# A change to a kernel

A Trainium2 kernel in Tile. Each change is traced through the code before it is run; then its result is given, and at the end why.

## The inputs

From the reference program:

~~~python
D_MODEL = 1024
BATCH = 1
SEQ = 512
DEPTH = 1
D_BRANCH = 512
N_BRANCHES = 3
EPS = 1e-6
GMLP_CHUNK = 128
GMLP_GROUPS = 4
GMLP_GDIM = D_BRANCH // GMLP_GROUPS
GLA_HEADS = 4
GLA_DK = D_BRANCH // 2 // GLA_HEADS
GLA_DV = D_BRANCH // GLA_HEADS
GLA_GATE_RANK = 16
GLA_GATE_TAU = 16.0
GLA_CHUNK = 64
DSA_HEADS = 4
DSA_HDIM = D_BRANCH // DSA_HEADS
DSA_IDX_HEADS = 4
DSA_IDX_DIM = 64
DSA_QBLOCK = 128
DSA_TOPK_MAX = 256
N_BUCKETS = 32
MAX_DISTANCE = 128
N_GROUPS = 4
EXPERTS_PER_GROUP = 4
N_EXPERTS = N_GROUPS * EXPERTS_PER_GROUP
D_EXPERT = 256
TOPK_IN_GROUP = 2
IN_SIZES = (
    D_BRANCH, D_BRANCH,
    GLA_HEADS * GLA_DK, GLA_HEADS * GLA_DK,
    GLA_HEADS * GLA_DV, GLA_HEADS * GLA_DV,
    GLA_GATE_RANK,
    DSA_HEADS * DSA_HDIM, DSA_HEADS * DSA_HDIM, DSA_HEADS * DSA_HDIM,
    DSA_IDX_HEADS * DSA_IDX_DIM, DSA_IDX_DIM, DSA_IDX_HEADS,
    N_BRANCHES * D_MODEL,
)
N_IN = sum(IN_SIZES)
N_META = 16
BLOCK_Q = 128
META_PAD = BLOCK_Q - N_META
def setup_inputs(seed=0):
    out = dict(first_inputs(seed))
    for name, value in second_inputs(seed + 1).items():
        if name != "x":
            out[name + "_2"] = value
    return out
def setup_inputs(seed=0):
    import zlib
    import numpy as np
    out = dict(_drawn_inputs(seed))
    spreads = {}
    factors = {'gmlp_ln_g': 4.503,
     'gmlp_ln_b': 22.964,
     'gmlp_b_s': 2.959,
     'gla_b_gate': 6.052,
     'gla_norm_g': 3.163,
     'dsa_qnorm_g': 8.0,
     'dsa_knorm_g': 8.0,
     'b_branch_gate': 4.775,
     'b_group': 51.369,
     'b_router': 44.499,
     'b_forget_2': 4.888,
     'g_ffn2_post_2': 3.684,
     'rel_bias': 4.629}
    for name, (base, spread) in spreads.items():
        noise = np.random.default_rng([zlib.crc32(name.encode()), seed]).standard_normal(out[name].shape)
        drawn = base * np.exp(spread * noise) if base else spread * noise
        out[name] = __import__('jax').numpy.asarray(drawn.astype(out[name].dtype))
    for name, factor in factors.items():
        out[name] = (out[name] * factor).astype(out[name].dtype)
    return out
~~~

## The kernel

This version passes the check below. Parts that the changes do not touch are left out, as marked.

~~~python
import math
from contextlib import ExitStack
import numpy as np
import concourse.bass as bass
import concourse.tile as tile
from concourse import mybir
from concourse._compat import with_exitstack
import concourse._compat as _compat
def _quiet(msg, *args, **kwargs):
    pass
_compat.warn_once_per_call_stack = _quiet
try:
    _compat.log.warn_once_per_call_stack = _quiet
    bass.log.warn_once_per_call_stack = _quiet
except Exception:
    pass
F32 = mybir.dt.float32
F32R = mybir.dt.float32r
I32 = mybir.dt.int32
AF = mybir.ActivationFunctionType
OP = mybir.AluOpType
AX = mybir.AxisListType
S = 512
D = 1024
KT = 8
EPS = 1e-6
NMETA = 16
L2 = S + NMETA
FF = 2816
FT = FF // 128
VEC = {}
def _vec_layout():
    pos = 0
    for name, n in (
        ("c", 8), ("b_mod", 48), ("g_norm1", 8), ("g_norm2", 8), ("gla_norm_g", 1),
        ("dsa_qnorm_g", 1), ("dsa_knorm_g", 1), ("b_branch_gate", 24),
        ("g_ffn1_pre_2", 8), ("g_ffn1_post_2", 8), ("g_mix_pre_2", 8), ("g_mix_post_2", 8),
        ("g_ffn2_pre_2", 8), ("g_ffn2_post_2", 8), ("conv_w_2", 12),
    ):
        VEC[name] = (pos, n)
        pos += n
    return pos
NVEC = _vec_layout()
def _fm(w):
    k, n = w.shape
    return w.reshape(k // 128, 128, n // 128, 128).transpose(2, 1, 0, 3).reshape(n // 128, 128, k)
def _tm(w):
    k = w.shape[0]
    return w.reshape(k // 256, 2, 128, 512).transpose(0, 2, 1, 3).reshape(k // 256, 128, 1024)
def _t5_buckets(n):
    d = np.arange(n)
    large = 16 + (np.log(np.maximum(d, 16).astype(np.float32) / np.float32(16))
                  / np.float32(math.log(8.0)) * np.float32(16)).astype(np.int32)
    return np.where(d < 16, d, np.minimum(large, 31))
# ... lines 55 to 109 left out
        w = f[f"w_ffn{i}_in_2"][0].reshape(8, 128, 2, FT, 128)
        o[f"wf{i}"] = np.ascontiguousarray(w.transpose(3, 2, 1, 0, 4).reshape(2 * FT, 128, 1024))
        w = f[f"w_ffn{i}_out_2"][0]
        o[f"wo{i}"] = np.ascontiguousarray(
            w.reshape(FT, 128, 8, 128).transpose(2, 1, 0, 3).reshape(8, 128, FF))
    q, k, v, fg, cb, cc, ci, ga, gc = np.split(
        f["w_in_2"][0], np.cumsum([512, 512, 512, 8, 512, 512, 512, 1024]).tolist(), axis=1)
    fp = np.zeros((D, 128), np.float32)
    fp[:, :8] = fg
    parts = [_fm(fp), _fm(q), _fm(k), _tm(v)]
    cc, ci, cb = _fm(cc), _fm(ci), _fm(cb)
    for j in range(4):
        parts += [cc[j:j + 1], ci[j:j + 1], cb[j:j + 1]]
    for b, g in ((f["w_conv_branch_2"][0], gc), (f["w_attn_branch_2"][0], ga)):
        b = b.reshape(4, 128, 4, 2, 128).transpose(2, 1, 3, 0, 4).reshape(4, 128, 1024)
        g = _fm(g)
        for j in range(4):
            parts.append(b[j:j + 1])
            parts.append(g[2 * j:2 * j + 2])
    parts.append(_fm(f["w_out_2"][0]))
    o["wb"] = np.concatenate(parts, 0)
    o["meta"] = np.ascontiguousarray(f["meta_tokens_2"].T.reshape(8, 128, NMETA).transpose(1, 0, 2))
    o["b_forget"] = f["b_forget_2"].reshape(8, 1)
    o["cm"], o["lv"] = _consts()
    return o
def _consts():
    cm = np.zeros((128, 4, 128), np.float32)
    p = np.arange(128)
    cm[p, 0, p] = 1.0
    cm[p, 1, 127 - p] = 1.0
    cm[:, 2, :] = (p[None, :] >= p[:, None])
    cm[:, 3, :] = np.where(p[None, :] <= p[:, None], 0.0, -1e30)
    lv = np.zeros((128, 8, 128), np.float32)
    for i in range(7):
        h = 64 >> i
        s, t = p[:, None] // h, p[None, :] // h
        lv[:, i, :] = ((s % 2 == 0) & (t == s + 1))
    lv[p, 7, p] = 1
    return cm, lv
AHEAD = 250
BEHIND = 600
FETCH = 600
SPLIT = 100
NEG = -3.0e38
TAKEN = -3.4e38
@with_exitstack
def kernel_body(ctx: ExitStack, tc: tile.TileContext, A, out, dbg=None):
    nc = tc.nc
    ve, sc, te, gp, sy = nc.vector, nc.scalar, nc.tensor, nc.gpsimd, nc.sync
    cst = ctx.enter_context(tc.tile_pool(name="cst", bufs=1))
    wst = ctx.enter_context(tc.tile_pool(name="wst", bufs=3))
    psp = ctx.enter_context(tc.tile_pool(name="psp", bufs=4, space=bass.MemoryType.PSUM))
    drp = ctx.enter_context(tc.tile_pool(name="drp", bufs=1, space=bass.MemoryType.DRAM))
    def acc():
        return psp.tile([128, 512], F32, tag="acc", name="acc")
    def aux():
        return psp.tile([128, 512], F32, tag="aux", name="aux", bufs=3)
    def dump(name, ap):
        if dbg is not None and name in dbg:
            sy.dma_start(dbg[name], ap)
    vec = cst.tile([128, NVEC + 5], F32, name="vec")
    sy.dma_start(vec, A["vec"])
    def V(name, i=0, n=1):
        p = VEC[name][0]
        return vec[:, p + i:p + i + n]
    cm = cst.tile([128, 4, 128], F32, name="cm")
    sy.dma_start(cm, A["cm"])
    ident, anti, upper, caus = (cm[:, i, :] for i in range(4))
    io4 = vec[:, NVEC:NVEC + 4]
    slot = vec[:, NVEC + 4:NVEC + 5]
    ones_d = cst.tile([128, 1], F32, name="ones_d")
    ve.memset(ones_d, 1.0 / D)
    ones_h = cst.tile([128, 1], F32, name="ones_h")
    ve.memset(ones_h, 1.0 / 128)
    ones_1 = cst.tile([128, 128], F32, name="ones_1")
    ve.memset(ones_1, 1.0)
    background = []
    def wload(src, n=1024):
        for _ in range(2):
            if background:
                background.pop(0)()
        with tc.high_priority(offset=AHEAD):
            raw = wst.tile([128, 1024], F32, tag="raw", name="raw", bufs=4)
            sy.dma_start(raw[:, :n], src)
            hi = wst.tile([128, 1024], F32R, tag="whi", name="whi")
            sc.activation(hi[:, :n], raw[:, :n], AF.Copy)
            lo = wst.tile([128, 1024], F32R, tag="wlo", name="wlo")
            ve.tensor_tensor(lo[:, :n], raw[:, :n], hi[:, :n].bitcast(F32), OP.subtract)
        return hi, lo
    def split(hi, lo, src):
        sc.activation(hi, src, AF.Copy)
        ve.tensor_tensor(lo, src, hi.bitcast(F32), OP.subtract)
    def mm3(ps, wh, wl, xh, xl, first, last):
        te.matmul(ps, wh, xh, start=first, stop=False)
        te.matmul(ps, wh, xl, start=False, stop=False)
        te.matmul(ps, wl, xh, start=False, stop=last)
    def lin_fm(src, xh, xl, k0=0, kt=KT):
        wh, wl = wload(src)
        ps = acc()
        for k in range(kt):
            c = slice((k0 + k) * 128, (k0 + k + 1) * 128)
            mm3(ps, wh[:, c], wl[:, c], xh[:, k, :], xl[:, k, :], k == 0, k == kt - 1)
        return ps
    def lin_tm(srcs, xh, xl):
        pss = [acc() for _ in range(4)]
        n = 2 * len(srcs)
        for i, src in enumerate(srcs):
            wh, wl = wload(src)
            for j in range(2):
                k = 2 * i + j
                c = slice(j * 512, (j + 1) * 512)
                for t in range(4):
                    r = slice(t * 128, (t + 1) * 128)
                    te.matmul(pss[t], xh[:, k, r], wh[:, c], start=k == 0, stop=False)
                    te.matmul(pss[t], xl[:, k, r], wh[:, c], start=False, stop=False)
                    te.matmul(pss[t], xh[:, k, r], wl[:, c], start=False, stop=k == n - 1)
        return pss
    wa = A["wa"]
    wpos = [0]
    def wnext(n=1, arr=None):
        arr = wa if arr is None else arr
        p = wpos[0]
        wpos[0] += n
        return arr[p] if n == 1 else [arr[p + i] for i in range(n)]
    res = ctx.enter_context(tc.tile_pool(name="res", bufs=1))
    wk = ctx.enter_context(tc.tile_pool(name="wk", bufs=4))
    b1x = ExitStack()
    b1 = b1x.enter_context(tc.tile_pool(name="b1", bufs=1))
    def rtile(name):
        return res.tile([128, KT, L2], F32, name=name, tag="x")[:, :, NMETA:]
    def w(n=512):
        return wk.tile([128, L2], F32, tag="w", name="w")[:, :n]
    def wd(n=512):
        return wk.tile([128, L2], F32, tag="wd", name="wd", bufs=4)[:, :n]
    def small(n, tag, bufs=2):
        return wk.tile([128, n], F32, tag=tag, name=tag, bufs=bufs)
    def s8(name, dt=F32):
        return b1.tile([128, 4, 512], dt, tag="s8", name=name, bufs=10)
    cact = cst.tile([128, 8], F32, name="cact")
# ... lines 249 to 251 left out
    mod = cst.tile([128, 48], F32, name="mod")
    def modulation(macc, i):
        for k in range(8):
            raw = wst.tile([128, 1024], F32, tag="raw", name="raw", bufs=4)
            sy.dma_start(raw, A["wmod"][i, k])
            if k == 0:
                ve.tensor_scalar(macc, raw, cact[:, k:k + 1], None, OP.mult)
            else:
                ve.scalar_tensor_tensor(macc, raw, cact[:, k:k + 1], macc, OP.mult, OP.add)
        ps = aux()
        for j in range(8):
            te.matmul(ps[:, j:j + 1], macc[:, j * 128:(j + 1) * 128], ones_1[:, 0:1], start=True, stop=True)
        ve.tensor_tensor(mod[:, i * 8:(i + 1) * 8], ps[:, :8], V("b_mod", i * 8, 8), OP.add)
    xt = rtile("xt")
    sy.dma_start(xt, A["xT"])
    def rsqrt_cols(dst, st, n, eps=EPS):
        x = small(16, "rq_x")[:, :n]
        t = small(16, "rq_t")[:, :n]
        ve.tensor_scalar(x, st, eps, None, OP.add)
        ve.tensor_scalar(t.bitcast(I32), x.bitcast(I32), 1, None, OP.logical_shift_right)
        ve.tensor_scalar(dst.bitcast(I32), t.bitcast(I32), -1.0, float(0x5F3759DF), OP.mult, OP.add)
        for _ in range(3):
            ve.tensor_tensor(t, dst, dst, OP.mult)
            ve.scalar_tensor_tensor(t, t, -0.5, x, OP.mult, OP.mult)
            ve.scalar_tensor_tensor(dst, t, 1.5, dst, OP.add, OP.mult)
    def sq_sum(st, src, col, first, last, w=w):
        sq = w()
        sc.activation(sq, src, AF.Square)
        for t in range(4):
            te.matmul(st[:, t:t + 1], sq[:, t * 128:(t + 1) * 128], col, start=first and t == 0,
                      stop=last and t == 3)
    def spread(cols, w=w):
        dg = w()
        for t in range(4):
            ve.tensor_scalar(dg[:, t * 128:(t + 1) * 128], ident, cols[:, t:t + 1], None, OP.mult)
        ps = aux()
        te.matmul(ps, ones_1, dg, start=True, stop=True)
        return ps
    def stat():
        return psp.tile([128, 16], F32, tag="st", name="st", bufs=1)
    hh = b1.tile([128, KT, S], F32R, name="hh", tag="hh")
    hl = b1.tile([128, KT, S], F32R, name="hl", tag="hl")
    def mod_norm(xt, hh, hl, g, sh, scl, each=None):
# ... lines 295 to 300 left out
        av = cst.tile([128, 8], F32, name="av" + g)
# ... lines 302 to 309 left out
    for i in (1, 0):
        modulation(b1.tile([128, 1024], F32, tag="t4a", name="macc"), i)
# ... lines 312 to 319 left out
    iw = b1.tile([128, 4, 4], F32, name="iw")
    pw = aux()
    for t in range(4):
        te.matmul(pw[:, t * 4:t * 4 + 4], misc[96:100, t * 128:(t + 1) * 128], ident[96:100, 96:100],
                  start=True, stop=True)
    ve.tensor_copy(iw, pw[:, :16].rearrange("p (a b) -> p a b", a=4))
    gw2 = wd(256)
# ... lines 327 to 329 left out
    lgate = b1.tile([128, 4, 256], F32, tag="t4b", name="lgate")
    for t in range(4):
        pz = aux()
        te.matmul(pz[:, :256], misc[64:80, t * 128:(t + 1) * 128], gw2[64:80, :], start=True, stop=True)
        ve.tensor_tensor(lgate[:, t, :], pz[:, :256], gbg, OP.add)
    rb = cst.tile([32, 4], F32, name="rb")
# ... lines 336 to 338 left out
    pl = aux()
    te.matmul(pl[0:4, :384], rb, bkt[0:32, 0:384], start=True, stop=True)
    line = w()
    ve.tensor_copy(line[0:4, 0:384], pl[0:4, :384])
    linedr = drp.tile([4, 384], F32, name="linedr")
    sy.dma_start(linedr, line[0:4, 0:384])
    dtp = b1.tile([128, 4, 256], F32, tag="t4a", name="dtp")
    for h in range(4):
# ... lines 347 to 349 left out
        pd = aux()
        te.matmul(pd[:, :256], anti, hank[:, 0:256], start=True, stop=True)
        ve.tensor_copy(dtp[:, h, :], pd[:, :256])
    masks = [caus]
    for i in range(1, 4):
        n = (i + 1) * 128
        score = b1.tile([128, 512], F32, tag="mk", name="score", bufs=3)
        for h in range(4):
            b = 64 * (h % 2)
            pr = aux()
            te.matmul(pr[:, :n], iq[b:b + 64, h // 2, i * 128:n], ik[b:b + 64, :n], start=True, stop=True)
            r = wd()
            sc.activation(r[:, :n], pr[:, :n], AF.Relu)
            if h == 0:
                ve.tensor_scalar(score[:, :n], r[:, :n], iw[:, i, h:h + 1], None, OP.mult)
            else:
                ve.scalar_tensor_tensor(score[:, :n], r[:, :n], iw[:, i, h:h + 1], score[:, :n],
                                        OP.mult, OP.add)
        gp.affine_select(out=score[:, i * 128:n], in_=score[:, i * 128:n], compare_op=OP.is_ge,
                         fill=NEG, base=0, pattern=[[-1, 128]], channel_multiplier=1)
        m8 = small(8, "m8")
        with tc.high_priority(offset=-BEHIND):
            for _ in range(16):
                ve.max(out=m8, in_=score[:, :n])
# ... lines 374 to 395 left out
    for i in range(4):
        n = (i + 1) * 128
        py = psp.tile([128, 512], F32, tag="st", name="py", bufs=1)
        for h in range(4):
            pl = aux()
            te.matmul(pl[:, :n], q8[:, h, i * 128:n], k8[:, h, :n], start=True, stop=True)
            lg = wd()
            ve.scalar_tensor_tensor(lg[:, :n], pl[:, :n], 128 ** -0.5, masks[i][:, :n], OP.mult, OP.add)
            a = max(n - 256, 0)
            ve.tensor_tensor(lg[:, a:n], lg[:, a:n], dtp[:, h, 256 - (n - a):], OP.add)
            mx = small(1, "mx")
            ve.tensor_reduce(mx, lg[:, :n], AX.X, OP.max, negate=True)
            sm = small(1, "sm")
            sc.activation(lg[:, :n], lg[:, :n], AF.Exp, bias=mx, accum_out=sm)
# ... lines 410 to 421 left out
    def bg_piece(i, n, k):
        raw, macc = bg[:, k % 3, :], bg[:, 3, :]
        sy.dma_start(raw, A["wmod"][i, k][:, n * 512:(n + 1) * 512])
        if k == 0:
            ve.tensor_scalar(macc, raw, cact[:, k:k + 1], None, OP.mult)
        else:
            ve.scalar_tensor_tensor(macc, raw, cact[:, k:k + 1], macc, OP.mult, OP.add)
        if k == 7:
            ps = aux()
            for j in range(4):
                te.matmul(ps[:, j:j + 1], macc[:, j * 128:(j + 1) * 128], ones_1[:, 0:1], start=True, stop=True)
            m = i * 8 + n * 4
            ve.tensor_tensor(mod[:, m:m + 4], ps[:, :4], V("b_mod", m, 4), OP.add)
    for i in (2, 4, 3, 5):
        for n in range(2):
            for k in range(8):
                background.append(lambda i=i, n=n, k=k: bg_piece(i, n, k))
    def gelu2(dst, ps):
        t = w()
        sc.activation(t, ps, AF.Square)
        ve.tensor_scalar(t, t, 0.044715, 1.0, OP.mult, OP.add)
        ve.tensor_tensor(t, t, ps, OP.mult)
        sc.activation(t, t, AF.Tanh, scale=math.sqrt(2.0 / math.pi))
        ve.scalar_tensor_tensor(dst, t, 1.0, ps, OP.add, OP.mult)
# ... lines 446 to 454 left out
    rc = small(16, "rc")
    rsqrt_cols(rc[:, 0:4], mv.rearrange("p (t two) -> p t two", two=2)[:, :, 1], 4, 4 * EPS)
    gl = s8("gl")
    sy.dma_start(gl[:, 0, :], A["gmlp_ln"][0:1, :].to_broadcast([128, 512]))
# ... lines 459 to 469 left out
    for g in range(4):
        ps = aux()
        for c in range(4):
            te.matmul(ps[:, c * 128:(c + 1) * 128], uv[:, 4 + c, g * 128:(g + 1) * 128],
                      gl[:, 3, g * 128:(g + 1) * 128], start=True, stop=True)
        y = w()
        ve.tensor_tensor(y.rearrange("p (c t) -> p c t", c=4), ps.rearrange("p (c t) -> p c t", c=4),
# ... lines 477 to 479 left out
    lv = cst.tile([128, 8, 128], mybir.dt.uint8, name="lv")
    lvf = wst.tile([128, 1024], F32, tag="raw", name="lvf", bufs=4)
# ... lines 482 to 484 left out
    for i in range(4):
        ps = lin_fm(wnext(), hh, hl)
        sc.activation(gqk[:, i, :], ps, AF.Copy, scale=0.125 if i < 2 else 1.0)
    sr = s8("sr")
    for i in range(4):
# ... lines 490 to 496 left out
    bbh = cst.tile([128, 24], F32, name="bbh")
    ve.tensor_scalar(bbh, V("b_branch_gate", 0, 24), 0.5, None, OP.mult)
    merged = rtile("merged")
    def branch(n, yh, yl, fin=None):
        for j in range(4):
            bh, bl = wload(wnext())
            for i in range(2):
# ... lines 504 to 506 left out
                sc.activation(th, pg, AF.Tanh, bias=bbh[:, n * 8 + m:n * 8 + m + 1], scale=0.5)
                pu = acc()
                for k in range(4):
                    c = slice((i * 4 + k) * 128, (i * 4 + k + 1) * 128)
                    mm3(pu, bh[:, c], bl[:, c], yh[:, k, :], yl[:, k, :], k == 0, k == 3)
                if n == 0:
                    ve.scalar_tensor_tensor(merged[:, m, :], th, 1.0, pu, OP.add, OP.mult)
                else:
                    ve.scalar_tensor_tensor(th, th, 1.0, pu, OP.add, OP.mult)
                    ve.tensor_tensor(merged[:, m, :], merged[:, m, :], th, OP.add)
# ... lines 517 to 527 left out
    for ti in range(2):
        ps = aux()
        for c in range(4):
            te.matmul(ps[:, c * 128:(c + 1) * 128], lgate[:, c, ti * 128:(ti + 1) * 128], upper,
                      start=True, stop=True)
        sc.activation(bcum[:, ti, :], ps, AF.Copy)
    T16 = 1.0 / 16
    kt = b1.tile([128, 4, 256], F32, tag="t4b", name="kt")
    eb = b1.tile([128, 2, 4], F32, name="eb")
    am = s8("am")
    gp.memset(am, 0.0)
    for ti in range(2):
# ... lines 540 to 555 left out
        for lev in range(8):
            if lev < 7:
                h = 64 >> lev
                z = wd()
                z4, b4, q4, k4 = (t.rearrange("p (n two h) -> p n two h", two=2, h=h) for t in (z, b, q, k))
                mid = b4[:, :, 0, h - 1:h].to_broadcast([128, 256 // h, h])
                ve.tensor_tensor(z4[:, :, 0, :], mid, b4[:, :, 0, :], OP.subtract)
# ... lines 563 to 566 left out
                zk = zq = z
            else:
                zk, zq = k, q
            for hd in range(2):
                r = slice(64 * hd, 64 * hd + 64)
                ps = aux()
                for c in range(4):
                    cc = slice(c * 128, (c + 1) * 128)
                    te.matmul(ps[:, cc], zk[r, cc], zq[r, cc], start=True, stop=True)
                ve.copy_predicated(am[:, 2 * ti + hd, :].rearrange("p (c t) -> p c t", c=4),
                                   lv[:, lev, None, :].to_broadcast([128, 4, 128]),
                                   ps.rearrange("p (c t) -> p c t", c=4))
    states = [None]
    for c in range(3):
        ps = aux()
        for hd in range(4):
            te.matmul(ps[64 * (hd % 2):64 * (hd % 2) + 64, (hd // 2) * 128:(hd // 2 + 1) * 128],
                      kt[:, c, hd * 64:(hd + 1) * 64], gv[:, c, hd * 128:(hd + 1) * 128],
                      start=True, stop=True)
        sn = b1.tile([128, 2, 128], F32, name="state", tag="state", bufs=3)
        if c == 0:
            ve.tensor_copy(sn, ps[:, :256].rearrange("p (a d) -> p a d", a=2))
        else:
            for ti in range(2):
                ve.scalar_tensor_tensor(sn[:, ti, :], states[c][:, ti, :], eb[:, ti, c:c + 1],
# ... lines 592 to 594 left out
    gng = cst.tile([128, 1], F32, name="gng")
    ve.tensor_scalar(gng, V("gla_norm_g"), 0.5, None, OP.mult)
    for hd in range(4):
        ps = aux()
        r = slice(64 * (hd % 2), 64 * (hd % 2) + 64)
        for c in range(4):
            cc = slice(c * 128, (c + 1) * 128)
            te.matmul(ps[:, cc], gv[:, c, hd * 128:(hd + 1) * 128], am[:, hd, cc], start=True, stop=c == 0)
            if c:
                te.matmul(ps[:, cc], states[c][r, hd // 2, :], qh[r, hd // 2, cc], start=False, stop=True)
        st = stat()
        sq_sum(st, ps, ones_h, True, True, wd)
        o = wd()
        ve.scalar_tensor_tensor(o, ps, gng, sr[:, hd, :], OP.mult, OP.mult)
# ... lines 609 to 622 left out
    SLOTS = 640 + 256
    disp = drp.tile([SLOTS, 1028], F32, name="disp")
    outr = drp.tile([SLOTS, 1024], F32, name="outr")
    mox = ExitStack()
    mo = mox.enter_context(tc.tile_pool(name="mo", bufs=1))
    def big(name, dt=F32R):
        return mo.tile([128, 4, 1024], dt, tag="big", name=name, bufs=4)
    def hrow():
        return mo.tile([128, 1028], F32, tag="ht", name="ht", bufs=2)
    def mt(name, *shape):
        return mo.tile([128, *shape], F32, name=name)
# ... lines 634 to 637 left out
    hres = res.tile([128, KT, L2], F32, name="hres", tag="x")
# ... lines 639 to 646 left out
    before = mt("before", 128)
    ve.tensor_tensor(before, upper, ident, OP.subtract)
    a2 = cst.tile([128, 8], F32, name="a2")
# ... lines 650 to 655 left out
    hall = mo.tile([128, 4, 1028], F32, name="hall")
    prt = psp.tile([128, 96], F32, tag="st", name="prt", bufs=1)
    tot = w()
    for m in range(KT):
# ... lines 660 to 663 left out
        if m == 0:
            sc.activation(tot, xm, AF.Square)
        else:
            sc.activation(sq, xm, AF.Square)
            if m < KT - 1:
                ve.tensor_tensor(tot, tot, sq, OP.add)
        for t in range(4):
            te.matmul(prt[:, t * 20:t * 20 + 20], xm[:, t * 128:(t + 1) * 128], wra[:, m, :],
                      start=m == 0 and t == 0, stop=False)
        for s_, f in ((tot, m == KT - 2), (sq, m == KT - 1)):
            for t in range(4 if f else 0):
                te.matmul(prt[:, 80 + t:81 + t], s_[:, t * 128:(t + 1) * 128], ones_d, start=False,
                          stop=m == KT - 1 and t == 3)
        pt = aux()
        for t in range(4):
# ... lines 679 to 711 left out
        return m
    goh = mt("goh", 4, 4)
    gm = first_of(lg[:, :, 0:4], goh, "g", 4)
    pp = aux()
    gflat = goh.rearrange("p t g -> p (t g)")
    te.matmul(pp[:, 0:16], ones_1, gflat, start=True, stop=True)
    te.matmul(pp[:, 16:32], before, gflat, start=True, stop=True)
    cp = mt("cp", 8, 4)
    ve.tensor_copy(cp, pp[:, 0:32].rearrange("p (t g) -> p t g", t=8))
    for t in range(1, 4):
        ve.tensor_tensor(cp[:, 4 + t, :], cp[:, 4 + t, :], cp[:, t - 1, :], OP.add)
        ve.tensor_tensor(cp[:, t, :], cp[:, t, :], cp[:, t - 1, :], OP.add)
    cnt, pos = cp[:, 3, :], cp[:, 4:8, :]
    moh, t4 = mt("moh", 4), mt("t4", 4)
    def dot4(dst, a, b):
        ve.tensor_tensor(t4, a, b, OP.mult)
        ve.tensor_reduce(dst, t4, AX.X, OP.add)
    b44 = lambda v: v[:, None, :].to_broadcast([128, 4, 4])
    key, km = mt("key", 4), mt("km", 1)
    ve.scalar_tensor_tensor(key, cnt, 4.0, io4, OP.mult, OP.subtract)
    ve.tensor_reduce(km, key, AX.X, OP.max)
    ve.tensor_scalar(moh, key, km, None, OP.is_equal)
    gidx = mt("gidx", 1)
    dot4(gidx, moh, io4)
    tabi = mo.tile([128, 8], I32, name="tabi")
    tab0 = mo.tile([128, 1], I32, name="tab0")
    ve.tensor_scalar(tab0, gidx, 24.0, None, OP.mult)
    gmm, pid = mt("gmm", 4, 4), mt("pid", 4)
    ve.tensor_tensor(gmm, goh, b44(moh), OP.mult)
    ve.scalar_tensor_tensor(gmm, pos, -4096.0, gmm, OP.add, OP.mult)
    ve.tensor_reduce(pid, gmm, AX.X, OP.add)
    ptk = [wd(256).bitcast(F32R) for _ in range(4)]
    for t in range(4):
        ve.tensor_scalar(ptk[t], io, pid[:, t:t + 1], None, OP.is_equal)
    rcb = w()
    for t in range(4):
        ve.tensor_scalar(rcb[:, t * 128:(t + 1) * 128], ones_1, rc4[:, t:t + 1], None, OP.mult)
    WHY = "the index of a group times its pieces, from a one-hot row"
    SPE = [mybir.EngineType.SP]
    def group_of(ap):
        return nc.values_load(ap, engines=SPE, min_val=0, max_val=72, skip_runtime_bounds_check_because=WHY)
    xd = big("xd").rearrange("p (h a) (b s) -> p h (a b) s", h=2, b=4)
    rawa = big("rawa", F32)
    NROW = 3
    CYC = ["a0", "a1", "a2", "a3"] + ["raw"] * 4 + ["b0", "b1", "b2", "b3"] + ["row"] * NROW
    npc = [0]
    rawb = [None]
    def wraw(src):
        tag = CYC[npc[0] % len(CYC)]
        npc[0] += 1
        if tag == "raw":
            raw = wst.tile([128, 1024], F32, tag=tag, name="raw", bufs=4)
        elif tag == "row":
            raw = mo.tile([128, 1024], F32, tag=tag, name="raw", bufs=NROW)
        else:
            if rawb[0] is None and tag[0] == "b":
                rawb[0] = big("rawb", F32)
            raw = (rawa if tag[0] == "a" else rawb[0])[:, int(tag[1]), :]
        with tc.high_priority(offset=FETCH):
            sy.dma_start(raw, src)
        return raw
    def wsplit(raw):
        with tc.high_priority(offset=SPLIT):
            hi = wst.tile([128, 1024], F32R, tag="whi", name="whi")
            lo = wst.tile([128, 1024], F32R, tag="wlo", name="wlo")
            split(hi, lo, raw)
        return hi, lo
    def piece(g, e, i):
        return A["we"][bass.ds(g + (e * 6 + i), 1)].rearrange("o p c -> (o p) c")
    g0 = group_of(tab0[0:1, 0:1])
    early = [wraw(piece(g0, 0, i)) for i in range(4)]
    ps = aux()
    for t in range(4):
        te.matmul(ps[:, 0:256], rcb[:, t * 128:(t + 1) * 128], ptk[t].bitcast(F32), start=t == 0, stop=t == 3)
    rcrow = w(256)
    sc.activation(rcrow, ps[:, 0:256], AF.Copy)
    for k in range(KT):
        ps = acc()[:, 0:256]
        c = slice(k * 128, (k + 1) * 128)
        for t in range(4):
            te.matmul(ps, xth[:, t, c], ptk[t], start=t == 0, stop=False)
            te.matmul(ps, xtl[:, t, c], ptk[t], start=False, stop=t == 3)
        xn = w(256)
        ve.scalar_tensor_tensor(xn, ps, a2[:, k:k + 1], rcrow, OP.mult, OP.mult)
        sc.activation(xd[:, 0, k, :], xn, AF.Identity, bias=sh2[:, k:k + 1])
        ve.scalar_tensor_tensor(xd[:, 1, k, :], xn, sh2[:, k:k + 1], xd[:, 0, k, :].bitcast(F32), OP.add, OP.subtract)
    tab = mt("tab", 8)
# ... lines 799 to 830 left out
    ve.tensor_reduce(tab[:, 6:7], nov, AX.X, OP.add)
    ve.tensor_copy(tabi[:, 0:7], tab[:, 0:7])
    lt, df = mt("lt", 4, 4), mt("df", 4)
    ve.tensor_tensor(df, base, osl, OP.subtract)
# ... lines 835 to 841 left out
    plci = mo.tile([128, 4], I32, name="plci")
# ... lines 843 to 861 left out
    sc.activation(w2, w2, AF.Exp)
    ve.tensor_scalar(w1, w2, 1.0, None, OP.add)
    ve.reciprocal(w1, w1)
    ve.scalar_tensor_tensor(w1, w1, 0.5, pg, OP.mult, OP.mult)
    ve.tensor_tensor(w2, w2, w1, OP.mult)
    ve.tensor_tensor(o1, o1, w1.to_broadcast([128, 4, 4]), OP.mult)
    ve.tensor_tensor(o2, o2, w2.to_broadcast([128, 4, 4]), OP.mult)
    ve.tensor_tensor(o1, o1, o2, OP.add)
    rows = [mo.tile([128, 1024], F32, tag="row", name=n, bufs=NROW) for n in ("ra2", "rsh2")]
    for cols, r in zip((a2, sh2), rows):
        for n in range(2):
            sc.activation(r[:, n * 512:(n + 1) * 512], spread(cols[:, n * 4:n * 4 + 4]), AF.Copy)
    sct = []
    ve.tensor_copy(hall[:, :, 1024:1028], o1)
    for t in range(4):
        h = hall[:, t, 0:1024]
        ve.scalar_tensor_tensor(h, h, rc4[:, t:t + 1], rows[0], OP.mult, OP.mult)
        ve.tensor_tensor(h, h, rows[1], OP.add)
        sct.append(gp.indirect_dma_start(
            out=disp, out_offset=bass.IndirectOffsetOnAxis(ap=plci[:, t:t + 1], axis=0),
            in_=hall[:, t, :], in_offset=None))
        for u in range(t):
            tc.declare_no_dep(sct[t].ins, sct[u].ins, reason="places are distinct")
    pcb = aux()
    for s in range(2):
        for t in range(4):
            te.matmul(pcb[:, s * 4:s * 4 + 4], ptk[t][:, s * 128:(s + 1) * 128].bitcast(F32), o1[:, t, :],
                      start=t == 0, stop=t == 3)
    cb0 = mt("cb0", 2, 4)
    ve.tensor_copy(cb0, pcb[:, 0:8].rearrange("p (s e) -> p s e", s=2))
    def load_tile(r0):
        xj = hrow()
        gp.dma_start(xj, disp[r0:r0 + 128, :])
        cb = mo.tile([128, 4], F32, tag="cb", name="cb", bufs=3)
        ve.tensor_copy(cb, xj[:, 1024:1028])
        xx = mo.tile([128, 2, KT, 128], F32R, tag="xx", name="xx", bufs=2)
        xh, xl = xx[:, 0], xx[:, 1]
        for n in range(2):
            pt = aux()
            for j in range(4):
                te.transpose(pt[:, j * 128:(j + 1) * 128], xj[:, n * 512 + j * 128:n * 512 + (j + 1) * 128], ident)
            split(xh[:, 4 * n:4 * n + 4, :], xl[:, 4 * n:4 * n + 4, :], pt.rearrange("p (k t) -> p k t", k=4))
        return xh, xl, cb
    def gate_up(raws, tiles, e):
        banks = [aux() for _ in tiles]
        for i, raw in enumerate(raws):
            wh, wl = wsplit(raw() if callable(raw) else raw)
            for j in range(2):
                k = 2 * i + j
                c = slice(j * 512, (j + 1) * 512)
                for ps, (xh, xl, _) in zip(banks, tiles):
                    te.matmul(ps, xh[:, k, :], wh[:, c], start=k == 0, stop=False)
                    te.matmul(ps, xl[:, k, :], wh[:, c], start=False, stop=False)
                    te.matmul(ps, xh[:, k, :], wl[:, c], start=False, stop=k == 7)
        acts = []
        for ps, (_, _, cb) in zip(banks, tiles):
            a = w(256)
            sc.activation(a, ps[:, 0:256], AF.Tanh, scale=0.5)
            ve.scalar_tensor_tensor(a, a, 1.0, ps[:, 0:256], OP.add, OP.mult)
            ve.scalar_tensor_tensor(a, a, cb[:, e:e + 1], ps[:, 256:512], OP.mult, OP.mult)
            acts.append(a)
        return acts
    def down(raws, acts, outs, e):
        parts = []
        for a in acts:
            pt = psp.tile([128, 256], F32, tag="st", name="pat", bufs=1)
            for j in range(2):
                te.transpose(pt[:, j * 128:(j + 1) * 128], a[:, j * 128:(j + 1) * 128], ident)
            ah = mo.tile([128, 2, 128], F32R, tag="ah", name="eah", bufs=2)
            al = mo.tile([128, 2, 128], F32R, tag="al", name="eal", bufs=2)
            split(ah, al, pt.rearrange("p (k t) -> p k t", k=2))
            parts.append((ah, al))
        for k, raw in enumerate(raws):
            wh, wl = wsplit(raw())
            for (ah, al), po in zip(parts, outs):
                for n in range(2):
                    c = slice(n * 512, (n + 1) * 512)
                    f, l = e == 0 and k == 0, e == 3 and k == 1
                    te.matmul(po[n], ah[:, k, :], wh[:, c], start=f, stop=False)
                    te.matmul(po[n], al[:, k, :], wh[:, c], start=False, stop=False)
                    te.matmul(po[n], ah[:, k, :], wl[:, c], start=False, stop=l)
    def store(po, r0):
        ot = hrow()
        for n in range(2):
            sc.activation(ot[:, n * 512:(n + 1) * 512], po[n], AF.Copy)
        sc.dma_start(outr[r0:r0 + 128, :], ot[:, 0:1024])
    def further(j):
        g = group_of(tabi[0:1, 4 + j:5 + j])
        t = load_tile(640 + 128 * j)
        po = [acc(), acc()]
        def rw(e, i):
            raw = wst.tile([128, 1024], F32, tag="raw", name="raw", bufs=4)
            sy.dma_start(raw, piece(g, e, i))
            return raw
        for e in range(4):
            acts = gate_up([lambda i=i: rw(e, i) for i in range(4)], [t], e)
            down([lambda i=i: rw(e, 4 + i) for i in range(2)], acts, [po], e)
        store(po, 640 + 128 * j)
    nover = nc.values_load(tabi[0:1, 6:7], min_val=0, max_val=2,
                           skip_runtime_bounds_check_because="at most two tiles can remain")
    with tc.If(nover > 0):
        further(0)
        with tc.If(nover > 1):
            further(1)
    gs = [g0, None, None, None]
    tiles = [[(xd[:, 0, :, s * 128:(s + 1) * 128], xd[:, 1, :, s * 128:(s + 1) * 128], cb0[:, s, :])
              for s in range(2)], None, None, None]
    outs = [None] * 4
    pend = None
    yts = []
    for p in range(4):
        for e in range(4):
            if e == 0 and p:
                gs[p] = group_of(tabi[0:1, p:p + 1])
            raws = early if p == e == 0 else [lambda i=i: wraw(piece(gs[p], e, i)) for i in range(4)]
            acts = gate_up(raws, tiles[p], e)
            if pend:
                pend()
            if e == 1 and p < 3:
                tiles[p + 1] = [load_tile(256 + 128 * p)]
            def pend(p=p, e=e, acts=acts):
                if e == 0:
                    outs[p] = [[acc(), acc()] for _ in tiles[p]]
                down([lambda i=i: wraw(piece(gs[p], e, 4 + i)) for i in range(2)], acts, outs[p], e)
                if e == 3 and p < 3:
                    for j, po in enumerate(outs[p]):
                        store(po, 128 * j if p == 0 else 128 + 128 * p)
            if p == 3 and e == 1:
                for t in range(4):
                    yts.append(hall[:, t, :])
                    gp.indirect_dma_start(out=hall[:, t, 0:1024], out_offset=None, in_=outr,
                                          in_offset=bass.IndirectOffsetOnAxis(ap=plci[:, t:t + 1], axis=0))
                plast = wd().bitcast(F32R)
                ve.tensor_scalar(plast, spread(plc), slot, None, OP.is_equal)
    banks = {}
    def back(k):
        ps = banks[k] = acc() if k < 2 else aux()
        for t in range(4):
            te.matmul(ps[:, t * 128:(t + 1) * 128], yts[t][:, k * 128:(k + 1) * 128], ident,
                      start=t == 0, stop=False)
    for k in range(5):
        back(k)
    pend()
    xx = mo.tile([128, 2, 1024], F32R, tag="xx", name="oo", bufs=2)
    oh, ol = xx[:, 0], xx[:, 1]
    for n in range(2):
        c = slice(n * 512, (n + 1) * 512)
        split(oh[:, c], ol[:, c], outs[3][0][n])
    def x2(k):
        if k not in banks:
            back(k)
        ps, c = banks[k], slice(k * 128, (k + 1) * 128)
        te.matmul(ps, oh[:, c], plast, start=False, stop=False)
        te.matmul(ps, ol[:, c], plast, start=False, stop=True)
        ve.scalar_tensor_tensor(x1[:, k, :], ps, mod[:, 40 + k:41 + k], x1[:, k, :], OP.mult, OP.add)
    for k in range(KT):
        x2(k)
    mox.close()
    dump("x2", x1)
    toks = [(16, 144), (144, 272), (272, 400), (400, 528), (0, 16)]
    def halves(n):
        return [(0, 264), (264, 528)] if n == L2 else [(0, n)]
    def lin2(outs, xh, xl, n, m=128):
        hs = halves(n)
        pss = [[acc() for _ in hs] for _ in outs]
        nk = sum(k for _, k in outs[0])
        k0 = 0
# ... lines 1029 to 1039 left out
    def sq2(tot, src, k):
        if k == 0:
            sc.activation(tot, src, AF.Square)
        else:
            sq = w(tot.shape[1])
            sc.activation(sq, src, AF.Square)
            ve.tensor_tensor(tot, tot, sq, OP.add)
    def rstd2(tot, n, eps=EPS):
        st = stat()
        ts = toks if n == L2 else [(a - 16, b - 16) for a, b in toks[:4]]
        for t, (a, b) in enumerate(ts):
            a2_ = min(a, n - 128)
# ... lines 1052 to 1059 left out
        for a, b in halves(n):
            ps = aux()
            te.matmul(ps[:, 0:b - a], ones_1, dg[:, a:b], start=True, stop=True)
            out.append((ps, (a, b)))
        return rc, out
    def pre_norm(h, g, uh, ul, n, pool):
        tot = w(n)
        for k in range(KT):
            sc.activation(uh[:, k, :], h[:, k, :], AF.Copy, scale=V(g, k))
            ve.scalar_tensor_tensor(ul[:, k, :], h[:, k, :], V(g, k), uh[:, k, :].bitcast(F32), OP.mult, OP.subtract)
            sq2(tot, h[:, k, :], k)
        rc, rs = rstd2(tot, n)
        row = pool.tile([128, n], F32, name="rsrow", tag="rsrow")
        for ps, (a, b) in rs:
            sc.activation(row[:, a:b], ps[:, 0:b - a], AF.Copy)
        return rc, row
    def post_norm(h, y, tot, g, n, eps):
        _, rs = rstd2(tot, n, eps)
        for k in range(KT):
            t = w(n)
            for ps, (a, b) in rs:
                ve.scalar_tensor_tensor(t[:, a:b], y[:, k, a:b], g[:, k:k + 1], ps[:, 0:b - a], OP.mult, OP.mult)
            ve.tensor_tensor(h[:, k, :], h[:, k, :], t, OP.add)
    def ffn(i, h, n):
        gh = cst.tile([128, 8], F32, name=f"gh{i}")
        ve.tensor_scalar(gh, V(f"g_ffn{i}_post_2", 0, 8), 0.5, None, OP.mult)
        with tc.tile_pool(name=f"ffn{i}", bufs=1) as fp:
            uh = fp.tile([128, KT, n], F32R, name="uh")
            ul = fp.tile([128, KT, n], F32R, name="ul")
            _, rs = pre_norm(h, f"g_ffn{i}_pre_2", uh, ul, n, fp)
            ah = fp.tile([128, FT, n], F32R, name="fah")
            al = fp.tile([128, FT, n], F32R, name="fal")
            for j in range(FT):
                wf = A[f"wf{i}"]
                if j == 0:
                    pa, pb = lin2([[(wf[2 * j], 8)], [(wf[2 * j + 1], 8)]], uh, ul, n)
                else:
                    (pa,) = lin2([[(wf[2 * j], 8)]], uh, ul, n)
                t, t2 = w(n), w(n)
# ... lines 1099 to 1108 left out
            y = fp.tile([128, KT, n], F32, name="fy", tag="uh")
# ... lines 1110 to 1121 left out
    with tc.tile_pool(name="at", bufs=1) as at:
        uh = at.tile([128, KT, L2], F32R, name="auh", tag="uh")
        ul = at.tile([128, KT, L2], F32R, name="aul", tag="ul")
        rc, rs = pre_norm(hres, "g_mix_pre_2", uh, ul, L2, at)
        rr = rs[:, NMETA:]
        def wb1():
            return [(wnext(1, wb), 8)]
        rh, rl = uh[:, :, NMETA:], ul[:, :, NMETA:]
        bf = cst.tile([8, 1], F32, name="bf")
# ... lines 1131 to 1142 left out
        nF = at.tile([8, L2], F32, name="nF")
        ve.tensor_tensor_scan(nF, one8[0:8], fn_[0:8], 0.0, OP.mult, OP.add)
        q8 = at.tile([128, 4, S], F32, name="aq")
# ... lines 1146 to 1148 left out
        k8 = at.tile([128, 4, L2], F32, name="ak")
# ... lines 1150 to 1153 left out
        v8 = at.tile([128, 5, 512], F32, name="av8")
        pss = [acc() for _ in range(4)] + [aux()]
        for i, src in enumerate(wnext(4, wb)):
            wh, wl = wload(src)
            for j in range(2):
                k = 2 * i + j
                c = slice(j * 512, (j + 1) * 512)
                for ps, (a, b) in zip(pss, toks):
                    o = ps[0:b - a, :]
                    te.matmul(o, uh[:, k, a:b], wh[:, c], start=k == 0, stop=False)
                    te.matmul(o, ul[:, k, a:b], wh[:, c], start=False, stop=False)
                    te.matmul(o, uh[:, k, a:b], wl[:, c], start=False, stop=k == 7)
        for t, (ps, (a, b)) in enumerate(zip(pss, toks)):
            sc.activation(v8[0:b - a, t, :], ps[0:b - a, :], AF.Copy, scale=rc[0:b - a, t:t + 1])
        yh = at.tile([128, 4, S], F32R, name="yah2")
        yl = at.tile([128, 4, S], F32R, name="yal2")
        for h in range(8):
            r = slice(64 * (h % 2), 64 * (h % 2) + 64)
            se = at.tile([8, 128], F32, name="se2", tag="se2", bufs=2)
            ve.tensor_copy(se, ident[0:8, h:h + 1].to_broadcast([8, 128]))
            fr = at.tile([128, L2], F32, name="fr", tag="fr", bufs=2)
            for a, b in ((0, 264), (264, 528)):
                ps = aux()
                te.matmul(ps[:, 0:264], se, nF[:, a:b], start=True, stop=True)
                sc.activation(fr[:, a:b], ps[:, 0:264], AF.Copy)
            py = psp.tile([128, 512], F32, tag="st", name="py", bufs=1)
            for i in range(4):
                n = NMETA + (i + 1) * 128
                qi = q8[r, h // 2, i * 128:(i + 1) * 128]
                lg = wd(L2)
                for a, b in ([(0, n)] if n <= 512 else [(0, 264), (264, 528)]):
                    ps = aux()
                    te.matmul(ps[:, 0:b - a], qi, k8[r, h // 2, a:b], start=True, stop=True)
                    ve.scalar_tensor_tensor(lg[:, a:b], ps[:, 0:b - a], 0.125, fr[:, a:b], OP.mult, OP.add)
                ve.tensor_tensor(lg[:, n - 128:n], lg[:, n - 128:n], caus, OP.add)
                mx = small(1, "mx")
                ve.tensor_reduce(mx, lg[:, :n], AX.X, OP.max, negate=True)
                sm = small(1, "sm")
                sc.activation(lg[:, :n], lg[:, :n], AF.Exp, bias=mx, accum_out=sm)
# ... lines 1193 to 1201 left out
                ptm = at.tile([16, 128], F32, name="ptm", tag="ptm", bufs=2)
                ve.tensor_copy(ptm, pm[0:16, 0:128])
                o = py[r, i * 128:(i + 1) * 128]
                vc = slice(h * 64, (h + 1) * 64)
                te.matmul(o, v8[0:16, 4, vc], ptm, start=True, stop=False)
                for j in range(i + 1):
                    te.matmul(o, v8[:, j, vc], pts[:, j * 128:(j + 1) * 128], start=False, stop=j == i)
            split(yh[r, h // 2, :], yl[r, h // 2, :], py[r, :])
        dump("yattn", yh.bitcast(F32))
        ch = at.tile([128, 4, S], F32R, name="ych2")
        cl = at.tile([128, 4, S], F32R, name="ycl2")
# ... lines 1213 to 1227 left out
        mg = at.tile([128, KT, S], F32, name="mg2", tag="mg")
        for n, (xh, xl) in enumerate(((ch, cl), (yh, yl))):
            for j in range(4):
                bh, bl = wload(wnext(1, wb))
                for i in range(2):
# ... lines 1233 to 1236 left out
                    sc.activation(th, th, AF.Tanh, scale=0.5)
                    pu = acc()
                    for k in range(4):
                        c = slice((i * 4 + k) * 128, (i * 4 + k + 1) * 128)
                        mm3(pu, bh[:, c], bl[:, c], xh[:, k, :], xl[:, k, :], k == 0, k == 3)
                    if n == 0:
                        ve.scalar_tensor_tensor(mg[:, m, :], th, 1.0, pu, OP.add, OP.mult)
                    else:
                        ve.scalar_tensor_tensor(th, th, 1.0, pu, OP.add, OP.mult)
                        ve.tensor_tensor(mg[:, m, :], mg[:, m, :], th, OP.add)
        mh = at.tile([128, KT, S], F32R, name="mh2", tag="uh")
        ml = at.tile([128, KT, S], F32R, name="ml2", tag="ul")
        for k in range(KT):
            split(mh[:, k, :], ml[:, k, :], mg[:, k, :])
        y = at.tile([128, KT, S], F32, name="my2", tag="mg")
# ... lines 1252 to 1260 left out
def kernel(**inputs):
    import concourse.bacc as bacc
    from concourse.bass_utils import run_bass_kernel_spmd
    arrays = _prep(inputs)
    nc = bacc.Bacc("TRN2", target_bir_lowering=False, num_devices=1)
    feeds, aps = {}, {}
    for name, a in arrays.items():
        a = np.ascontiguousarray(a)
        feeds[f"in_{name}_dram"] = a
        aps[name] = nc.dram_tensor(f"in_{name}_dram", a.shape, mybir.dt.from_np(a.dtype),
                                   kind="ExternalInput").ap()
    out = nc.dram_tensor("out_0_dram", (128, KT, S), F32, kind="ExternalOutput").ap()
    with tile.TileContext(nc) as tc:
        kernel_body(tc, aps, out)
    r = run_bass_kernel_spmd(nc, [feeds], core_ids=[0])
# ... lines 1276 to 1278 left out
~~~

## The check

Each version is built for the chip and then run in the instruction-level simulator with its race detector on. The run must end, and the outputs must be finite and agree with the reference within bounds. A version can fail by a data race, a semaphore race, a deadlock, NaN or inf, wrong values, a read of memory that it has not written, or a refusal by the build. The simulator fills memory that was never written with NaN and refuses most reads of bytes that still belong to an earlier tile. Tile gives a tile its slot at its first write; tiles of one tag take their slots in the order in which the code first writes them, while other ready work may be reordered; a deadlock over slots is found when the kernel is built.

## Change 1, to the kernel above

~~~diff
--- before.py
+++ after.py
@@ -150,6 +150,7 @@
 BEHIND = 600
 FETCH = 600
 SPLIT = 100
+WHEN = (0, 2)
 NEG = -3.0e38
 TAKEN = -3.4e38
 @with_exitstack
@@ -957,12 +958,6 @@
             acts = gate_up([lambda i=i: rw(e, i) for i in range(4)], [t], e)
             down([lambda i=i: rw(e, 4 + i) for i in range(2)], acts, [po], e)
         store(po, 640 + 128 * j)
-    nover = nc.values_load(tabi[0:1, 6:7], min_val=0, max_val=2,
-                           skip_runtime_bounds_check_because="at most two tiles can remain")
-    with tc.If(nover > 0):
-        further(0)
-        with tc.If(nover > 1):
-            further(1)
     gs = [g0, None, None, None]
     tiles = [[(xd[:, 0, :, s * 128:(s + 1) * 128], xd[:, 1, :, s * 128:(s + 1) * 128], cb0[:, s, :])
               for s in range(2)], None, None, None]
@@ -971,6 +966,13 @@
     yts = []
     for p in range(4):
         for e in range(4):
+            if (p, e) == WHEN:
+                nover = nc.values_load(tabi[0:1, 6:7], min_val=0, max_val=2,
+                                       skip_runtime_bounds_check_because="at most two tiles can remain")
+                with tc.If(nover > 0):
+                    further(0)
+                    with tc.If(nover > 1):
+                        further(1)
             if e == 0 and p:
                 gs[p] = group_of(tabi[0:1, p:p + 1])
             raws = early if p == e == 0 else [lambda i=i: wraw(piece(gs[p], e, i)) for i in range(4)]
~~~

### Trace

1. The diff, hunk by hunk.
- Hunk 1 adds `WHEN = (0, 2)`, read only by the test in hunk 3.
- Hunk 2 removes the `nover` load and the nested `tc.If` blocks calling `further(0)` and `further(1)` from before the expert loop. Touched: `tabi`, PSUM tags "acc", "aux", "st", SBUF tags "raw", "whi", "wlo", "w", "xx", "ht", "cb", "ah", "al", DRAM `disp` and `outr`.
- Hunk 3 puts the same block at the top of trip p=0, e=2, before that trip's `gate_up` and `pend()`.

2. What the block needs from PSUM. The pool is `psp = ... tile_pool(name="psp", bufs=4, space=PSUM)`, and `acc()` gives no `bufs`, so "acc" has 4 slots. "aux" has `bufs=3`, "st" has `bufs=1`: 4 + 3 + 1 = 8 banks, each tag with its own slots. The Trainium skill, page "PSUM — Partial Sum Buffer", gives 8 banks of 2 KiB per partition; a [128, 512] fp32 tile fills one. `further` runs `po = [acc(), acc()]`, so it needs 2 "acc" slots. They are first written in `down` by `te.matmul(po[n], ah[:, k, :], wh[:, c], start=f, ...)` with e=0, k=0, and last read in `store(po, 640 + 128 * j)`, all inside the `If`.

3. State of "acc" at the old position. The last `acc()` before it is `ps = acc()[:, 0:256]` in the `xd` loop, read at once by `ve.scalar_tensor_tensor(xn, ps, ...)`. `outs = [None] * 4` comes after the block. No printed "acc" tile had a reader later than the block, so the slots could all be released before it.

4. The loop by hand up to the new position. `tiles[0]` has two entries (`for s in range(2)`).
- p=0, e=0: `gate_up(early, tiles[0], 0)` takes 2 "aux" banks and returns 2 "w" tiles. `pend` is None. `pend(p=0, e=0)` is defined.
- p=0, e=1: `gate_up` for expert 1, then `pend()` with e=0 runs `outs[0] = [[acc(), acc()] for _ in tiles[0]]`, which is 2 × 2 = 4 tiles. `down` writes them: for k=0, `zip(parts, outs)` covers both tiles and n = 0, 1, so all four receive a matmul, with `f = e == 0 and k == 0` true. All four take their slot here: 4 of 4 "acc" slots are held. Then `tiles[1] = [load_tile(256)]`, and `pend(p=0, e=1)` is defined.
- p=0, e=2: `(p, e) == WHEN` holds, and the `If` is traced here.

5. When are the four `outs[0]` slots released? They are written again by `pend(0,1)` in trip (0,2), after the `If`; by `pend(0,2)` in trip (0,3); by `pend(0,3)` in trip (1,0), where `l = e == 3 and k == 1` stops the group and `store(po, 128 * j)` reads them at rows 0 and 128. A slot is released only after all its accessors, so the earliest release is after those stores in trip (1,0).

6. Can the later work run ahead of the `If` and free two "acc" slots? An `If` block is scheduled as one unit, with nothing from outside interleaved. For `po[0]` to get a slot, a store of trip (1,0) must have finished, which needs `down` for experts 1, 2 and 3 of p=0. Each begins with `pt = psp.tile([128, 256], F32, tag="st", name="pat", bufs=1)`. Tiles of one tag are first written in code order. Inside `further(0)`, `down` writes a "pat" tile for each of e = 0..3; all four stand in the code before the "pat" tiles of `pend(0,1)`. The chain:
- `pend(0,1)`'s first "pat" follows `further(0)`'s e=3 "pat" in the tag order.
- That e=3 "pat" transposes `acts` from `gate_up` at e=3, whose weights come from `wsplit` under tags "whi" and "wlo" (3 slots each, the `bufs=3` of `wst`).
- Earlier in that tag order stand the two pairs of `further`'s `down` at e=0 and the two at e=1; their last readers are matmuls into `po[n]`. Three such pairs fill the tags, the third being e=1, k=0, and none is released without `po`.
- `po[0]` waits for a release of `outs[0]`, which waits for `pend(0,1)`.
The chain closes on itself: a cycle over slots, with no order of ready work that breaks it.

7. Does the value of `nover` matter? Both bodies are traced by Python and scheduled at build whatever `tabi[0:1, 6:7]` will hold. The slots are handed out at build, so the cycle of step 6 is met even for inputs where `nover` is 0.

8. Tag "xx", `bufs=2`. `tiles[1]` from `load_tile(256)` holds one slot until trip (1,3). `further(0)` takes the second and frees it after its e=3 `gate_up`; `further(1)` follows its use. Two slots would suffice. `xd` belongs to "big".

9. Tag "cb", `bufs=3`: `tiles[1]` holds one, `further` one each, 3 at most. Tag "ht", `bufs=2`: each `xj` is released after its eight transposes and the `cb` copy, each `ot` after its DMA to `outr`.

10. Tag "w", 4 slots from `wk`. The two `acts` of (0,1) stay live across the `If` until `pend(0,1)`. `further` holds one `a` at a time per expert, leaving one spare; `rcrow` and `rcb` were last read before the loop. Lines 799 to 861 are partly left out and are not guessed at.

11. Tags "aux" and "raw". The (0,1) banks are fully read within `gate_up`, and `load_tile`'s `pt` by `split`, so 3 are free. In `CYC`, `early` is pieces 0 to 3 (a0 to a3), `gate_up` (0,1) takes 4 to 7 ("raw" × 4), `pend(0,0)` takes 8 and 9 (b0, b1). The four "raw" tiles are consumed by `wsplit` in (0,1), before `rw` asks for the tag.

12. Moved reads and writes. `tabi[:, 0:7]` is written by `ve.tensor_copy(tabi[:, 0:7], tab[:, 0:7])` before the loop, covering columns 4, 5 and 6. `disp` rows 640 to 895 follow the `sct` scatters as before. `outr` rows 640 to 895 are still stored before the gather at (3,1). No operand or engine changes. All ordering comes from Tile; no hand-written wait goes with the removed block.

13. Weighing. Steps 8 to 12 leave room or keep the earlier order. Steps 4 to 6 show six "acc" tiles needed at once against four slots, with the release of the four placed behind the block that waits for them. This holds on every schedule and arises at build, ahead of anything the simulator could meet. The forecast is a deadlock over "acc" slots found when the kernel is built.

Verdict before the run: it deadlocks (chance of passing: 3 in 100).

### Result

The version deadlocked.

~~~text
DeadlockException: Deadlock detected!
Tile xx_5227 (needed by I-5219, BassTileConditionalBlock from kernel.py::972) is waiting for a slot of tag 'xx' (without tag= or offset=, a tile's tag is its name) of pool 'mo' (bufs=2); only 1 of that tag's slots is held (by xx_5197), but this control-flow block can't start until as many are free as its body uses.
If the tiles on a line above must be live at the same time, raise bufs= for their tag or give some of them another tag.
  line 1275, in kernel: with tile.TileContext(nc) as tc:
~~~

## Trying a fix

The block at line 972 needs both "xx" slots of pool "mo" (bufs=2) free before it starts: further(0) and further(1) each write one in load_tile. WHEN = (0, 2) places it after load_tile(256), so the holder xx_5197 is tiles[1], read only in trips (1,0) to (1,3), behind the block. Step 8 counted live tiles, but a block reserves its slots beforehand. The same slip stands for "acc", where outs[0] holds all 4, and likely for "w", where acts hold 2 of 4. The repair tried here empties these tags first. At (1,0), a flushed pend() finishes expert 3, stores outs[0] and releases acts; load_tile(256) then follows the block. An earlier trip leaves outs[0] or acts held, and more bufs for "acc" would exceed 8 banks.

~~~diff
--- before.py
+++ after.py
@@ -151,5 +151,5 @@
 FETCH = 600
 SPLIT = 100
-WHEN = (0, 2)
+WHEN = (1, 0)
 NEG = -3.0e38
 TAKEN = -3.4e38
@@ -968,4 +968,6 @@
         for e in range(4):
             if (p, e) == WHEN:
+                pend()
+                pend = None
                 nover = nc.values_load(tabi[0:1, 6:7], min_val=0, max_val=2,
                                        skip_runtime_bounds_check_because="at most two tiles can remain")
@@ -974,4 +976,5 @@
                     with tc.If(nover > 1):
                         further(1)
+                tiles[p] = [load_tile(256)]
             if e == 0 and p:
                 gs[p] = group_of(tabi[0:1, p:p + 1])
@@ -980,5 +983,5 @@
             if pend:
                 pend()
-            if e == 1 and p < 3:
+            if e == 1 and 0 < p < 3:
                 tiles[p + 1] = [load_tile(256 + 128 * p)]
             def pend(p=p, e=e, acts=acts):
~~~

Before the block, pend() stores outs[0] and uses the last acts, and no "xx" or "cb" tile is held, so its tags are as free as at the old position. No tile is enlarged. tiles[1] is loaded before its first gate_up, and outr is complete before the gather at (3,1). The flush shifts which CYC buffer the two pieces of the flushed pend() and the four of gate_up at (1,0) take; a hoisted fetch meeting the block is the remaining risk, and it looks small. Chance of passing: 84 in 100.

The patched version passed the check.

The run confirms that the block builds and passes at (1,0) with the three tags emptied; no hunk was tested alone, and it was not run on a chip. "An earlier trip leaves outs[0] or acts held" is false for (0,0), where neither exists. The patch cures the fault for the check. It gives up the (0, 2) position and, at the block, the overlap of `gate_up` with the pending `down` and the early `load_tile(256)`.

## Why change 1 failed

The rule comes from the message: a control-flow block cannot start until as many slots are free as its body uses, the nested block included. Before the change, both conditional blocks stood before the loop, where no printed "xx" tile existed (`xd` is under "big"), so both slots were free and no `outs` or `acts` tile had been made. The same rule bears on "acc" and "w", which no run tested separately; the body makes 8 `w(256)` tiles, 4 per `further`, on 4 slots.

On a chip. The build stops while the instructions are being ordered, so no program exists and nothing reaches a chip.

The trace in hindsight. The trace reached the deadlock by a second fault, not the reported one. Steps 4 to 6 decided it: `outs[0]` holds 4 of 4 "acc" slots across the block; no run tested that fault alone, and the patched version removes it by running the last `pend()` of p=0, with its stores, before the block. Step 8 is false: "Two slots would suffice"; the block needs 2 free "xx" slots at entry, and 1 is free. Step 10's "leaving one spare" uses the same count of live tiles: 2 "w" slots are free, while the body makes 4 `a` tiles per `further` (not run separately). Step 13's "leave room" inherits both. Step 2's 2 "acc" slots are the count for one `further`; the whole block makes 4 "acc" tiles. Step 10 also stopped at left-out lines. Step 7 holds: the failure came at build, before `nover` had a value.

To carry over. When a control-flow block such as `tc.If` is placed or moved, count for every tag its body allocates how many slots the whole body uses, nested blocks included, against the slots left free by tiles that live across the block. Reuse one after another inside the body does not bring the need down to one slot: the two "xx" tiles, used in turn, needed both slots free at entry. The need does not exceed the tag's `bufs`: the passing body makes 8 "w" tiles on 4 slots.
